# A change to a kernel

A Trainium2 kernel in raw Bass. Each change is traced through the code before it is run; then its result is given, and at the end why.

## The inputs

From the reference program:

~~~python
D_MODEL = 1024
BATCH = 1
SEQ = 1024
DEPTH = 1
DEC_BATCH = 1
DEC_SEQ = 64
PAST_LEN = 512
CHUNK = 64
D_MIX = D_MODEL
RW_WIDTH = D_MIX // 2
RW_HD = 64
RW_HEADS = RW_WIDTH // RW_HD
RW_W_RANK = 64
RW_A_RANK = 64
RW_G_RANK = 128
RW_COLS = 3 * RW_WIDTH + RW_W_RANK + RW_A_RANK + RW_G_RANK
RW_GN_EPS = 64e-5
DA_WIDTH = D_MIX - RW_WIDTH
DA_HEADS = 4
DA_HD = 64
DA_VD = 2 * DA_HD
DA_COLS = 3 * DA_WIDTH
DA_SCALE = 1.0 / math.sqrt(DA_HD)
ROT_DIM = DA_HD // 4
ROPE_THETA = 500000.0
Q_BLOCK = 128
IN_COLS = RW_COLS + DA_COLS
PEER_HEADS = 8
PEER_NKEYS = 128
PEER_N = PEER_NKEYS * PEER_NKEYS
PEER_DK = 256
PEER_HALF = PEER_DK // 2
PEER_TOPK = 16
PEER_BLOCK = 128
LN_EPS = 1e-5
ALPHA = (2.0 * DEPTH) ** 0.25
BETA = (8.0 * DEPTH) ** -0.25
kernel_name = 'hymba_rwkv7_diffattn_peer_stream_step'
~~~

The reference program's inputs, by name, type and shape:

~~~text
x_prompt: float32 [1, 1024, 1024]
x_sample: float32 [1, 64, 1024]
cache_k: float32 [1, 1, 512, 4, 128]
cache_v: float32 [1, 1, 512, 4, 128]
state_wkv: float32 [1, 1, 8, 64, 64]
state_shift: float32 [1, 1, 1, 1792]
ln_in_g: float32 [1024]
ln_in_b: float32 [1024]
w_in: float32 [1, 1024, 3328]
shift_mu: float32 [1, 1792]
rw_w0: float32 [1, 512]
rw_w2: float32 [1, 64, 512]
rw_a0: float32 [1, 512]
rw_a2: float32 [1, 64, 512]
rw_g2: float32 [1, 128, 512]
rw_kk: float32 [1, 512]
rw_ka: float32 [1, 512]
rw_rk: float32 [1, 8, 64]
rw_lnx_g: float32 [1, 512]
rw_lnx_b: float32 [1, 512]
da_lq1: float32 [1, 64]
da_lk1: float32 [1, 64]
da_lq2: float32 [1, 64]
da_lk2: float32 [1, 64]
da_subln_g: float32 [1, 128]
w_out: float32 [1, 1024, 1024]
ln1_g: float32 [1, 1024]
ln1_b: float32 [1, 1024]
peer_wq: float32 [1, 1024, 2048]
peer_subkeys: float32 [1, 8, 2, 128, 128]
peer_u: float32 [1, 16384, 1024]
peer_v: float32 [1, 16384, 1024]
ln2_g: float32 [1, 1024]
ln2_b: float32 [1, 1024]
~~~

## The kernel

This version passes the check below. Parts that the changes do not touch are left out, as marked.

~~~python
from contextlib import ExitStack
import math
import numpy as np
import concourse.bass as bass
from concourse import mybir
F32 = mybir.dt.float32
I32 = mybir.dt.int32
U32 = mybir.dt.uint32
ALU = mybir.AluOpType
ACT = mybir.ActivationFunctionType
AX = mybir.AxisListType
P = 128
D = 1024
KT = D // P
SEQ, DEC, PAST = 1024, 64, 512
CH = 64
HD = 64
RW = 512
NJ = RW // P
RW_COLS = 1792
DA = 512
ROT = 16
# ... lines 23 to 28 left out
PH, NK, TOPK = 8, 128, 16
SLOTS = PH * TOPK
SEG = 256
NCH = SEG // CH
NT = SEG // P
# ... lines 34 to 37 left out
QUAD = 32
EIGHTH = 8
MU, W0, A0, KKW, KAW, RKW, LXG, LXB, SHIFT, SUBG = 0, 14, 18, 22, 26, 30, 34, 38, 42, 56
NPAR = 57
ROW_A, ROW_B = 4, 12
NCAND = ROW_A * TOPK + ROW_B * 4
NBLOCK = P + HD + 2 * P + 2 * CH + CH + 6 * CH + SEG + TOPK + QUAD + NPAR + P
LOW = -3.0e38
class Segment:
    def __init__(self, n, sample, start, width):
        self.n, self.sample, self.start, self.width = n, sample, start, width
        self.rows = min(width, P)
        self.tiles = (width + P - 1) // P
        self.chunks = width // CH
        self.last = sample or start + width == SEQ
# ... lines 53 to 71 stand in the diff
def merged(s):
    out = stage("embed", 1, [("main", "embed", s, 0)])[0]
    for j in range(NJ):
        *r, a = stage("pair", 1, [("main", k, s, j) for k in ("rwkv", "levels", "chunks")] + [("attn", "attn", s, j)])
        r = [x for y in r for x in y]
        late = len(r) - 4
        places = [0, 1, 2, 3] + [3 + (late - 3) * (i + 1) // (len(a) - 4) for i in range(len(a) - 4)]
# ... lines 79 to 86 stand in the diff
    return SLOTS // folds(g)
# ... lines 88 to 90 left out
    return sum(u_pieces(x) for x in range(g))
# ... lines 92 to 97 left out
def pieces_before(g):
    return sum(v_pieces(x) for x in range(g))
def fills(g):
    return QUAD // EIGHTH
# ... lines 102 to 109 stand in the diff
        return [("raw", 5, 0.5), ("shifted", 1, 4), ("decay", 1, 3), ("grams", 1, 2)]
    if kind == "levels":
        return [("level", 1.2, 0.7)] * 5
    if kind == "chunks":
        return [("p1", 0.7, 0.6), ("u", 0.7, 0.6), ("state", 0.7, 0.6)] * s.chunks + [("mean", 1, 1), ("variance", 1, 1.5), ("end", 1, 2)]
    if kind == "attn":
        steps = [("qkv", 4, 0.5), ("rope", 1, 1.5)]
        for t in range(s.tiles):
            n = len(maps(s, t))
# ... lines 119 to 127 stand in the diff
    left_v = [(q, c) for q in range(v_pieces(g - 1)) for c in range(2)] if g > 0 else []
# ... lines 129 to 153 left out
def ring_homes():
    wide_from = pieces_before(len(TILES) - 2) + BESIDE
    times = [0, 0, u_before(len(TILES)) // 2, u_before(len(TILES)) // 2]
    last, homes = [None] * 4, []
    for n in range(pieces_before(len(TILES))):
        half = n % 2 if n < wide_from else (n - wide_from) % 4
        times[half] += 1
        homes.append((half, times[half], last[half]))
        last[half] = n
    return homes
# ... lines 164 to 175 stand in the diff
            at = end
    for g in range(SEGMENTS[-1].first_tile, len(TILES) + 1):
        order += alternate(g)
    return order
class Tally:
    def __init__(self, eng, own):
        self.eng, self.own, self.seen, self.made = eng, own, {}, 0
    def next(self, sem, n=1):
        self.seen[sem.name] = self.seen.get(sem.name, 0) + n
        self.eng.wait_ge(sem, self.seen[sem.name])
    def rounds(self, sem, n=1):
# ... lines 187 to 189 left out
    def link(self, ins):
        self.made += 1
        ins.then_inc(self.own, 1)
        self.eng.wait_ge(self.own, self.made)
# ... lines 194 to 196 left out
def build(nc, ins, outs):
# ... lines 198 to 200 left out
    with ctx:
# ... lines 202 to 215 left out
        ident = part(P)
# ... lines 217 to 225 left out
        par = part(NPAR)
# ... lines 227 to 235 left out
        lora_wa = sb("lora_wa", [P, RW])
        lora_g = sb("lora_g", [P, RW])
        rope = sb("rope", [P, len(TILES), ROT])
        ln2 = sb("ln2", [P, 2, D])
        hT = sb("hT", [P, KT, SEG])
        mixT = sb("mixT", [P, KT, SEG])
        wts = sb("wts", [P, 2, KT, 3 * P])
        wl_al = sb("wl_al", [P, SEG])
        gate_in = sb("gate_in", [P, SEG])
# ... lines 245 to 248 left out
        idx_t = sb("idx_t", [P, 2, NT, P], I32)
        ring_u = sb("ring_u", [P, ROWS, D])
        ring_v = sb("ring_v", [P, ROWS, D])
        h1 = sb("h1", [P, 4, D])
# ... lines 253 to 261 left out
        top = [0]
        def carve(*shape):
# ... lines 264 to 268 left out
                return a
# ... lines 270 to 285 stand in the diff
        delta = carve(SEG)
        lw = carve(SEG)
        cum = carve(SEG)
        cumx = carve(SEG)
        a_t = carve(SEG)
# ... lines 291 to 294 left out
        top[0] = 0
# ... lines 296 to 301 left out
        top[0] = early_end
        rkv = carve(3, SEG)
        g_t = carve(SEG)
# ... lines 305 to 332 left out
        top[0] = 2 * NCAND + SLOTS * TOPK
# ... lines 334 to 336 left out
        qsT = carve(2, SEG)
        shift_rows = carve(P)[0:14, :]
        assert top[0] <= 3000
        top[0] = 3000
        scores = carve(NT, 2 * PH, NK)
        v16 = carve(NT, 2 * PH, TOPK)
        i16f = carve(2 * PH, TOPK)
        work = carve(NK)
        t16 = carve(NT, PH, TOPK)
# ... lines 346 to 351 left out
        top[0] = 0
        cand = carve(2, NCAND)
        hot = carve(SLOTS, TOPK)
        top[0] = 8900
        i16 = carve(NT, 2 * PH, TOPK).bitcast(U32)
        pos = carve(NT, PH, TOPK).bitcast(U32)
        posb = carve(4, PH * TOPK).bitcast(U32)
        skT = carve(2 * PH, NK)
        idx_f = carve(NT, SLOTS)
        top[0] = 9600
        lam_work = carve(HD)
        lam_in = carve(4, HD)
        pm = ctx.enter_context(nc.psum_tensor("pm", [P, 6, 512], F32))
# ... lines 365 to 376 left out
        S = {n: sem(n) for n in names}
# ... lines 378 to 381 left out
        def enter(eng, me, kind, s, j):
            place = {"embed": 0, "rwkv": 1 + j, "attn": 1, "project": 1 + NJ}[kind]
            attn = NJ * s.n + {"embed": 0, "rwkv": 0, "attn": j, "project": NJ}[kind]
            for other in ("sp", "act", "pe", "dve"):
                if other != me:
                    eng.wait_ge(S["bar_" + other], PER_SEG_MAIN * s.n + place + 1)
                    if attn:
                        eng.wait_ge(S["abar_" + other], attn)
        def leave(eng, me, chain="main"):
# ... lines 391 to 397 left out
        def interleave(mixing, u_part, v_part, extra):
            for kind, g, arg in order:
# ... lines 400 to 403 left out
                elif kind == "v":
                    v_part(g, *arg)
# ... lines 406 to 416 stand in the diff
            return slice(c * CH, c * CH + CH)
        def halves():
            return (slice(0, HD), slice(HD, P))
# ... lines 420 to 425 stand in the diff
            return range(3 * j, min(3 * j + 3, 2 * PH))
# ... lines 427 to 430 left out
        SETS = []
        for s in SEGMENTS:
# ... lines 433 to 444 stand in the diff
        def _(sp):
            tl = Tally(sp, None)
            loaded = [0]
# ... lines 448 to 454 stand in the diff
            sp.sem_inc(S["bar_sp"], 1)
            sp_steps = []
            for s in SEGMENTS:
# ... lines 458 to 464 stand in the diff
                    if s.n > 0:
                        tl.next(S["keys_found"])
                        load_set(set_number("embed", s, 0) + 1)
                    for t in range(s.tiles):
                        sp.dma_start(x_in[0:s.rows, t, :], x_rows(s, t)).then_inc(S[f"x_in{t}"], 16)
                        if t == 0:
                            for i, name in enumerate(("ln_in_g", "ln_in_b")):
                                sp.dma_start(ln_mix[:, i, :], ins[name].partition_broadcast(P)).then_inc(S["lnm_in"], 16)
# ... lines 473 to 482 left out
                    sp.sem_inc(S["bar_sp"], 1)
# ... lines 484 to 488 left out
                        sp.sem_inc(S["bar_sp"], 1)
# ... lines 490 to 497 left out
                        sp.sem_inc(S["bar_sp"], 1)
                elif kind == "attn":
# ... lines 500 to 508 left out
                    for t in range(s.tiles):
                        tl.next(S["roped"])
                        r = slice(s.start + t * P, s.start + t * P + s.rows)
                        sp.dma_start(out_k[0, 0, r, j, :], qk[0:s.rows, t, P:2 * P]).then_inc(S["kv_stored"], 16)
                        sp.dma_start(out_v[0, 0, r, j, :], vals[0:s.rows, s.past // P + t, :]).then_inc(S["kv_stored"], 16)
                    tl.next(S["kv_stored"], 32 * s.tiles)
                    tl.next(S["qkT_read"], 2 * s.tiles)
                    if not s.sample:
                        sp.dma_start(kt_d[j, :, s.past:s.past + s.width], keysT[:, s.past:s.past + s.width]).then_inc(S["kt_stored"], 16)
# ... lines 518 to 528 stand in the diff
                    if s.sample:
# ... lines 530 to 547 stand in the diff
            pool.memset(spread_w[:, :, :, :, :].rearrange("p a b c d -> p (a b c d)"), 0.0)
# ... lines 549 to 598 left out
        def _(act):
# ... lines 600 to 624 left out
            def extra(kind, g):
# ... lines 626 to 631 left out
                elif kind == "close":
# ... lines 633 to 635 left out
                    if g > 0:
# ... lines 637 to 642 stand in the diff
                        enter(act, "act", kind, s, j)
                        for t in range(s.tiles):
                            tl.next(S["mv"])
                            act.activation(sd1[0:s.rows], mv1[0:s.rows, 1:2], ACT.Sqrt, bias=eps_ln[0:s.rows, :]).then_inc(S["sd"], 1)
                            for i in range(2):
                                tl.next(S["t_full"])
                                act.activation(hT[:, 4 * i:4 * i + 4, sl(s, t)],
# ... lines 650 to 655 stand in the diff
# ... lines 656 to 658 left out
                        act.activation(gate_in[:, 0:s.width], gate_in[:, 0:s.width], ACT.Sigmoid)
# ... lines 660 to 676 stand in the diff
# ... lines 677 to 728 left out
                    elif kind == "attn":
# ... lines 730 to 743 left out
                        for t in range(s.tiles):
# ... lines 745 to 769 left out
                            act.activation(rms[0:r], ss[0:r], ACT.Sqrt, bias=eps_ln[0:r, :], scale=1.0 / P).then_inc(S["rms_ready"], 1)
                            yield "probs"
                            tl.next(S["oT_full"])
                            act.activation(mixT[:, NJ + j, sl(s, t)], pm[:, 4, P:P + r], ACT.Copy, scale=sub_scale[:, :]).then_inc(S["oT_read"], 1)
                            yield "out"
# ... lines 775 to 784 stand in the diff
                                tl.next(S["t_full"])
                                act.activation(hT[:, 4 * i:4 * i + 4, sl(s, t)],
                                               pm[:, 4 + i, :].rearrange("p (k n) -> p k n", n=P)[:, :, 0:s.rows],
# ... lines 788 to 807 stand in the diff
                            tl.next(S["shift_full"])
                            act.activation(shift_rows, pm[0:14, 4, 0:P], ACT.Copy).then_inc(S["shift_read"], 1)
                    elif kind == "topk":
                        tl.next(S["max_exp"])
                        act.activation(t16[0:s.rows, j], t16[0:s.rows, j], ACT.Exp).then_inc(S["exp_ready"], 1)
# ... lines 813 to 823 stand in the diff
# ... lines 824 to 827 left out
        def _(pe):
# ... lines 829 to 831 left out
            pe.sem_inc(S["bar_pe"], 1)
            def dense(out, lhs, rhs, more=False):
# ... lines 834 to 842 stand in the diff
                                         ident[0:s.rows, 0:s.rows])
                    x.then_inc(S["t_full"], 1)
# ... lines 845 to 873 left out
            def extra(kind, g):
                if kind == "open" and g > 0:
# ... lines 876 to 881 left out
                    else:
# ... lines 883 to 888 stand in the diff
                        enter(pe, "pe", kind, s, j)
# ... lines 890 to 897 stand in the diff
                            dense(pm[:, 2 + x, 0:s.width], lambda k: column(k0, x)[:, k, :], lambda k: hT[:, k, 0:s.width]
                                  ).then_inc(S["lora_full"], 1)
                        leave(pe, "pe")
# ... lines 901 to 917 stand in the diff
# ... lines 918 to 969 left out
                    elif kind == "chunks":
# ... lines 971 to 996 left out
                        if s.last:
# ... lines 998 to 1008 stand in the diff
                        k0 = set_number("attn", s, j)
                        pe.wait_ge(S[f"w{k0 % 2}"], weights_in(k0))
                        for t in range(s.tiles):
                            dense(pm[0:s.rows, 3 + t, 0:3 * P], lambda k: hT[:, k, sl(s, t)],
                                  lambda k: wts[:, k0 % 2, k, :]).then_inc(S["qkv_full"], 1)
# ... lines 1014 to 1024 left out
                        for t in range(s.tiles):
# ... lines 1026 to 1054 left out
                            pe.transpose(pm[:, 4, P:P + r], o_s[0:r], ident[0:r, 0:r]).then_inc(S["oT_full"], 1)
                            yield "out"
                        tl.next(S["oT_read"])
# ... lines 1058 to 1121 stand in the diff
            interleave({c: mixing(STEPS[c]) for c in STEPS}, u_part, v_part, extra)
        @block.vector
        def _(v):
# ... lines 1125 to 1139 left out
            def layer_norm(x, stats, mv, sd, r, gain, said, dev, ready, src=None):
                src = x if src is None else src
# ... lines 1142 to 1149 left out
            def shift(dst, src, w, mu, kept, tmp):
                tl.link(v.tensor_copy(src[:, 0:1], kept))
# ... lines 1152 to 1157 stand in the diff
                    row, slot = n % HALVES * PIECE + k, q * PIECE + k
# ... lines 1159 to 1186 left out
            def mixing(steps):
                for kind, s, j in steps:
# ... lines 1189 to 1203 left out
                    elif kind == "rwkv":
# ... lines 1205 to 1208 left out
                        if s.n == 0 and j == 0:
                            v.wait_ge(S["late_in"], 16 * 7)
# ... lines 1211 to 1217 stand in the diff
                            if x == 1:
# ... lines 1219 to 1280 left out
                    elif kind == "attn":
# ... lines 1282 to 1319 left out
                            yield "out"
# ... lines 1321 to 1332 stand in the diff
                            layer_norm(h1[0:s.rows, g % 4, :], st3, mv3, sd3, s.rows, ln_mix, S["mv"], S["sd"], S["h_ready"],
# ... lines 1334 to 1367 stand in the diff
                        p_flat = pos[0:r, t].rearrange("p h k -> p (h k)")
# ... lines 1369 to 1401 left out
def top16(v, tl, x, work, values, places):
    tl.link(v.max(values[:, 0:8], x))
    tl.link(v.max_index(places[:, 0:8], values[:, 0:8], x))
    tl.link(v.match_replace(work, values[:, 0:8], x, LOW))
    tl.link(v.max(values[:, 8:16], work))
    tl.link(v.max_index(places[:, 8:16], values[:, 8:16], work))
# ... lines 1408 to 1412 left out
    half = ROT // 2
    pos = np.concatenate([np.arange(SEQ), PAST + np.arange(DEC)]).astype(np.float32)
    inv = np.power(np.float32(THETA), -np.arange(half, dtype=np.float32) * np.float32(2.0 / ROT)).astype(np.float32)
    ang = pos[:, None] * inv[None, :]
    both = np.concatenate([np.cos(ang), np.sin(ang)], 1).astype(np.float32)
# ... lines 1418 to 1422 left out
    sets = [w_in[:, 3 * RW:3 * RW + 2 * P]]
# ... lines 1424 to 1441 left out
    parts = [np.eye(P), r == t, same, same / HD] + causal + [first] + lower
# ... lines 1443 to 1452 left out
    arrays, ins = {}, {}
    for name in _INS:
        arrays[f"in_{name}"] = np.ascontiguousarray(inputs[name])
        ins[name] = nc.dram_tensor(f"in_{name}", arrays[f"in_{name}"].shape, F32, kind="ExternalInput").ap()
# ... lines 1457 to 1465 left out
        ins[name] = nc.dram_tensor(f"in_{name}", arrays[f"in_{name}"].shape, F32, kind="ExternalInput").ap()
# ... lines 1467 to 1470 left out
~~~

## The check

Each version is built for the chip and then run in the instruction-level simulator with its race detector on. The run must end, and the outputs must be finite and agree with the reference within bounds. A version can fail by a data race, a semaphore race, a deadlock, NaN or inf, wrong values, a read of memory that it has not written, or a refusal by the build. The simulator fills memory that was never written with NaN and refuses most reads of bytes that still belong to an earlier tile. The race detector takes semaphore waits and drains, with what follows from them, as order. Queue order serves between TensorE's matmuls and transposes, except in the row-tile case below; on another engine it does not order a compute instruction's write after an earlier compute instruction's read, whatever the distance. It also counts as data races, when nothing orders them, two engines on one PSUM bank and 32-partition quadrant, reads included; two matmuls from different row tiles of one tiling mode into one bank and quadrant; and two Pool instructions in which different Q7 cores both read or both write the same 16 partitions, the cores being counted from each operand's start partition. A wait on an engine's compute instruction covers its earlier compute instructions. Most reads of SBUF or PSUM bytes last written under another tensor's name are refused, padding included.

## Change 1, to the kernel above

~~~diff
--- before.py
+++ after.py
@@ -53,19 +53,25 @@
         self.past = PAST if sample else start
         self.first_tile = n * NT
         self.pos = (SEQ if sample else start)
+        self.passes = [[t] for t in range(self.tiles)] if n == 0 else [list(range(self.tiles))]
 SEGMENTS = [Segment(i, False, i * SEG, SEG) for i in range(SEQ // SEG)] + [Segment(SEQ // SEG, True, 0, DEC)]
 TILES = [(s, t) for s in SEGMENTS for t in range(s.tiles)]
 def main_steps(s):
     steps = [("embed", s, 0)]
     for j in range(NJ):
         steps += [("rwkv", s, j), ("levels", s, j), ("chunks", s, j)]
-    steps += [("project", s, 0), ("query", s, 0)]
-    steps += [("topk", s, t) for t in range(s.tiles)]
-    return steps
+    return steps + [x for part in closing(s) for x in part]
+def closing(s):
+    if len(s.passes) == 1:
+        return [("project", s, 0), ("norm", s, 0), ("query", s, 0)] + [("topk", s, t) for t in range(s.tiles)], []
+    return ([("project", s, 0), ("norm", s, 0), ("query", s, 0), ("project", s, 1), ("topk", s, 0)],
+            [("norm", s, 1), ("query", s, 1), ("topk", s, 1)])
+def pass_number(s, i):
+    return sum(len(x.passes) for x in SEGMENTS[:s.n]) + i
 def maps(s, t):
     return [(0, 1)] if s.past + t * P + s.rows <= 512 else [(0,), (1,)]
 def stage(name, n, parts):
-    out = [[((chain, x[0]), x[1], x[2]) for x in cuts(kind, s)] for chain, kind, s, j in parts]
+    out = [[((chain, x[0]), x[1], x[2]) for x in cuts(kind, s, j)] for chain, kind, s, j in parts]
     all_u, all_v = (sum(x[i] for y in out for x in y) for i in (1, 2))
     u, v = BUDGET[name]
     return [[(x[0], x[1] / all_u * u / n, x[2] / all_v * v / n) for x in y] for y in out]
@@ -79,8 +85,19 @@
         for i, x in enumerate(r):
             out.append(x)
             out += [y for y, at in zip(a, places) if at == i]
-    out += stage("project", 1, [("main", "project", s, 0)])[0] + stage("query", 1, [("main", "query", s, 0)])[0]
-    return out + [x for t in range(s.tiles) for x in stage("topk", s.tiles, [("main", "topk", s, t)])[0]]
+    return out + closed(s, 0)
+def closed(s, part):
+    out = []
+    for kind, _, j in closing(s)[part]:
+        n = s.tiles if kind == "topk" else len(s.passes)
+        if kind == "project" and len(s.passes) == 1:
+            both = stage("project", 1, [("main", "project", s, j), ("main", "norm", s, j)])
+            out += both[0] + both[1]
+        elif kind in ("query", "topk"):
+            out += stage(kind, n, [("main", kind, s, j)])[0]
+        elif len(s.passes) > 1:
+            out += stage("project", n * 3, [("main", kind, s, j)])[0]
+    return out
 def folds(g):
     return P // TILES[g][0].rows
 def u_slots(g):
@@ -102,8 +119,9 @@
 def block_pieces(g):
     return v_pieces(g) // fills(g)
 STEPS = {"main": [x for s in SEGMENTS for x in main_steps(s)], "attn": [("attn", s, j) for s in SEGMENTS for j in range(NJ)]}
+FIRST_ROUND = 0.42
 BUDGET = {"embed": (0.065, 0.09), "pair": (0.67 / NJ, 0.54 / NJ), "project": (0.135, 0.055), "query": (0.085, 0.13), "topk": (0.045, 0.185)}
-def cuts(kind, s):
+def cuts(kind, s, j):
     if kind == "embed":
         return [("tile", 1, 2)] * s.tiles + [("lora", 4, 0.5), ("end", 0.5, 2)]
     if kind == "rwkv":
@@ -119,9 +137,11 @@
             steps += [("scores", 1 / n, 0.5 / n), ("max", 0.7 / n, 1 / n)] * n + [("probs", 1.5, 0.5), ("out", 1, 0.7)]
         return steps + [("end", 0.5, 0.5)]
     if kind == "project":
-        return [("set", 1, 0.7)] * KT + [("tile", 0.5, 2)] * s.tiles
+        return [("set", 1, 0.7)] * KT
+    if kind == "norm":
+        return [("tile", 0.5, 2)] * len(s.passes[j])
     if kind == "query":
-        return [("query", 1, 1)] * (2 * PH) + [("keys", 0.5, 2)] * s.tiles
+        return [("query", 1, 1)] * (2 * PH) + [("keys", 0.5, 1)]
     return [("ranks", 1, 1), ("first", 1, 2), ("second", 1, 2)]
 def spread(g, mixes):
     left_u = [(q, part) for q in range(u_pieces(g)) for part in range(2)] if g < len(TILES) else []
@@ -164,12 +184,12 @@
 def plan():
     order = [("mix", None, x[0]) for x in merged(SEGMENTS[0])]
     for s in SEGMENTS[:-1]:
-        mixes = merged(SEGMENTS[s.n + 1])
+        mixes = closed(s, 1) + merged(SEGMENTS[s.n + 1])
         rounds = range(s.first_tile, s.first_tile + s.tiles)
         share, at, half = [x[1] / sum(y[1] for y in mixes) + x[2] / sum(y[2] for y in mixes) for x in mixes], 0, 0.0
         for g in rounds:
             end = at
-            while end < len(mixes) and (g == rounds[-1] or half < 2.0 * (g - rounds[0] + 1) / s.tiles):
+            while end < len(mixes) and (g == rounds[-1] or half < 2.0 * (FIRST_ROUND if g == 0 else (g - rounds[0] + 1) / s.tiles)):
                 half += share[end]
                 end += 1
             order += spread(g, mixes[at:end])
@@ -270,16 +290,16 @@
             names = "abcd"[:len(shape)]
             kw = {c: v for c, v in zip(names[1:], shape[1:])}
             return a.rearrange(f"p ({' '.join(names)}) -> p {' '.join(names)}", **kw)
-        top[0] = 3000
+        top[0] = 3000 + NT * D
         ln_mix = carve(2, D)
         top[0] = 0
         st1 = carve(2, 6)
         mv1 = carve(2)
         sd1 = carve(1)
+        top[0] = 4200
         raw2 = carve(2, SEG + 1)
         dif = carve(SEG)
-        assert top[0] <= 3000
-        top[0] = 3000 + 2 * D
+        top[0] = 3000
         x_in = carve(NT, D)
         top[0] = 0
         raw = carve(3, SEG + 1)
@@ -406,11 +426,15 @@
                 else:
                     extra(kind, g)
             assert all(next(x, None) is None for x in mixing.values())
+        def head_bank(t, c):
+            return 2 + t + 2 * (c // 2 % 2)
         def score_map(s, t, c):
             nk = s.past + t * P + s.rows
             if len(maps(s, t)) == 1:
                 return pm[0:s.rows, 3 + c, 0:nk]
             return pm[0:s.rows, 3:5, :].rearrange("p a n -> p (a n)")[:, 0:nk]
+        def columns(s, i):
+            return slice(s.passes[i][0] * P, s.passes[i][-1] * P + s.rows)
         def sl(s, t):
             return slice(t * P, t * P + s.rows)
         def cols(s, c):
@@ -420,6 +444,7 @@
         def x_rows(s, t):
             src = ins["x_sample"] if s.sample else ins["x_prompt"]
             return src[0, s.start + t * P:s.start + t * P + s.rows, :]
+        RAW = ((1, 0), (2, 2), (0, 1))
         def column(k, x):
             return wts[:, k % 2, :, x * P:(x + 1) * P]
         def queries(j):
@@ -433,12 +458,10 @@
             SETS.append(("embed", 0))
             for j in range(NJ):
                 SETS += [("rwkv", j), ("attn", j)]
-            SETS += [("out", i) for i in range(3)] + [("q", i) for i in range(6)]
-        PER_SEG = 2 * NJ + 1 + 9
-        def set_number(kind, s, j):
-            base = s.n * PER_SEG
-            return base + {"embed": 0, "rwkv": 1 + 2 * j, "attn": 2 + 2 * j, "out": 2 * NJ + 1 + j,
-                           "q": 2 * NJ + 4 + j}[kind]
+            SETS += ([("out", i) for i in range(3)] + [("q", i) for i in range(6)]) * len(s.passes)
+        HOME = {x: i for i, x in enumerate(SETS[:2 * NJ + 1 + 9])}
+        def set_number(kind, s, j, i=0):
+            return s.n * (2 * NJ + 1) + 9 * pass_number(s, i if kind in ("out", "q") else 0) + HOME[kind, j]
         def weights_in(k):
             return 16 * (k // 2 + 1)
         @block.sync
@@ -448,7 +471,7 @@
             def load_set(k):
                 if k < len(SETS):
                     n = set_width(*SETS[k])
-                    src = ins["sets"][k % PER_SEG, :, 0:KT * n].rearrange("p (k n) -> p k n", n=n)
+                    src = ins["sets"][HOME[SETS[k]], :, 0:KT * n].rearrange("p (k n) -> p k n", n=n)
                     sp.dma_start(wts[:, k % 2, :, 0:n], src).then_inc(S[f"w{k % 2}"], 16)
             sp.dma_start(block_in[:, :], ins["block"]).then_inc(S["const_in"], 16)
             sp.dma_start(lam_in[:, :, :], ins["lams"].rearrange("p (a b) -> p a b", b=HD)).then_inc(S["const_in"], 16)
@@ -458,7 +481,8 @@
                 sp_steps.append(("embed", s, 0))
                 for j in range(NJ):
                     sp_steps += [("rwkv", s, j), ("attn", s, j), ("chunks", s, j)]
-                sp_steps += [("project", s, 0), ("query", s, 0)]
+                for i in range(len(s.passes)):
+                    sp_steps += [("project", s, i), ("query", s, i)]
             for kind, s, j in sp_steps:
                 out_k, out_v = (k_s, v_s) if s.sample else (k_p, v_p)
                 if kind == "embed":
@@ -518,11 +542,12 @@
                         tl.next(S["kt_stored"], 16)
                     sp.sem_inc(S["abar_sp"], 1)
                 elif kind == "project":
-                    enter(sp, "sp", kind, s, j)
-                    for i, name in enumerate(("ln1_g", "ln1_b")):
-                        sp.dma_start(ln_mix[:, i, :], ins[name][0].partition_broadcast(P)).then_inc(S["lnm_in"], 16)
-                    sp.dma_start(skT[:, :, :], ins["subkeys"].rearrange("p (c n) -> p c n", n=NK)).then_inc(S["sk_in"], 16)
-                    base = set_number("out", s, 0)
+                    if j == 0:
+                        enter(sp, "sp", kind, s, j)
+                        for i, name in enumerate(("ln1_g", "ln1_b")):
+                            sp.dma_start(ln_mix[:, i, :], ins[name][0].partition_broadcast(P)).then_inc(S["lnm_in"], 16)
+                        sp.dma_start(skT[:, :, :], ins["subkeys"].rearrange("p (c n) -> p c n", n=NK)).then_inc(S["sk_in"], 16)
+                    base = set_number("out", s, 0, j)
                     for i in range(3):
                         tl.next(S["wset"])
                         load_set(base + i + 2)
@@ -530,18 +555,19 @@
                         sp.wait_ge(S["h_ready"], 2 * len(TILES))
                         sp.dma_start(h1[s.rows:2 * s.rows, s.first_tile % 4, :], h1[0:s.rows, s.first_tile % 4, :]).then_inc(S["h1_twin"], 16)
                 elif kind == "query":
-                    base = set_number("q", s, 0)
+                    base = set_number("q", s, 0, j)
                     for i in range(6):
                         n = len(queries(i))
                         tl.next(S["q_full"], n)
-                        if i >= 0 and i < 5:
+                        if i < 5 or j + 1 < len(s.passes):
                             load_set(base + i + 2)
                     if s.last:
                         dst = sh_s if s.sample else sh_p
                         tl.next(S["shift_read"])
                         sp.dma_start(dst[0, 0, 0].rearrange("(c p) -> c p", p=P), shift_rows).then_inc(S["shift_stored"], 16)
                         tl.next(S["shift_stored"], 16)
-                    sp.sem_inc(S["bar_sp"], 1)
+                    if j + 1 == len(s.passes):
+                        sp.sem_inc(S["bar_sp"], 1)
         @block.gpsimd
         def _(pool):
             tl = Tally(pool, S["own_pool"])
@@ -637,6 +663,11 @@
                         rows = TILES[g - 1][0].rows
                         tl.next(S["mv2s"])
                         act.activation(sd2[0:rows, :], mv2[0:rows, 1:2], ACT.Sqrt, bias=eps_ln[0:rows, :]).then_inc(S["sd2s"], 1)
+            def turned(s, t):
+                act.wait_ge(S["idx_turned"], s.first_tile + s.tiles)
+                if s.n >= 2:
+                    act.wait_ge(S["v_summed"], pieces_before(SEGMENTS[s.n - 1].first_tile))
+                act.activation(idx_t[:, s.n % 2, t, 0:s.rows], pm[:, 5, t * P:t * P + s.rows], ACT.Copy).then_inc(S["idx_t_ready"], 1)
             def mixing(steps):
                 for kind, s, j in steps:
                     if kind == "embed":
@@ -650,6 +681,9 @@
                                                pm[:, i, :].rearrange("p (k n) -> p k n", n=P)[:, :, 0:s.rows],
                                                ACT.Copy).then_inc(S["t_read"], 1)
                             yield "tile"
+                        if s.n > 0:
+                            for t in range(SEGMENTS[s.n - 1].tiles):
+                                turned(SEGMENTS[s.n - 1], t)
                         for x in range(2):
                             tl.next(S["lora_full"])
                             act.activation(raw2[:, x, 1:1 + s.width], pm[:, 2 + x, 0:s.width], ACT.Copy).then_inc(S["lora_read"], 1)
@@ -660,17 +694,17 @@
                         leave(act, "act")
                         yield "end"
                     elif kind == "rwkv":
+                        w = s.width
+                        for x, bank in RAW:
+                            tl.next(S["raw_full"])
+                            act.activation(raw[:, x, 1:1 + w], pm[:, bank, 0:w], ACT.Copy).then_inc(S["raw_read"], 1)
                         enter(act, "act", kind, s, j)
-                        w = s.width
-                        for x in (1, 0, 2):
-                            tl.next(S["raw_full"])
-                            act.activation(raw[:, x, 1:1 + w], pm[:, x, 0:w], ACT.Copy).then_inc(S["raw_read"], 1)
                         tl.next(S["lo_full"])
-                        act.activation(lw[:, 0:w], pm[:, 1, 0:w], ACT.Sigmoid, bias=par[:, W0 + j:W0 + j + 1]).then_inc(S["lo_sig"], 1)
+                        act.activation(lw[:, 0:w], pm[:, 0, 0:w], ACT.Sigmoid, bias=par[:, W0 + j:W0 + j + 1]).then_inc(S["lo_sig"], 1)
                         tl.next(S["lo_full"])
-                        act.activation(a_t[:, 0:w], pm[:, 0, 0:w], ACT.Sigmoid, bias=par[:, A0 + j:A0 + j + 1]).then_inc(S["lo_sig"], 1)
+                        act.activation(a_t[:, 0:w], pm[:, 2, 0:w], ACT.Sigmoid, bias=par[:, A0 + j:A0 + j + 1]).then_inc(S["lo_sig"], 1)
                         tl.next(S["lo_full"])
-                        act.activation(g_t[:, 0:w], pm[:, 2, 0:w], ACT.Copy).then_inc(S["lo_sig"], 1)
+                        act.activation(g_t[:, 0:w], pm[:, 1, 0:w], ACT.Copy).then_inc(S["lo_sig"], 1)
                         yield "raw"
                         yield "shifted"
                         tl.next(S["cum_ready"])
@@ -775,10 +809,12 @@
                         leave(act, "act", "attn")
                         yield "end"
                     elif kind == "project":
-                        enter(act, "act", kind, s, j)
+                        if j == 0:
+                            enter(act, "act", kind, s, j)
                         for n in range(KT):
                             yield "set"
-                        for t in range(s.tiles):
+                    elif kind == "norm":
+                        for t in s.passes[j]:
                             tl.next(S["mv"])
                             act.activation(sd3[0:s.rows], mv3[0:s.rows, 1:2], ACT.Sqrt, bias=eps_ln[0:s.rows, :]).then_inc(S["sd"], 1)
                             for i in range(2):
@@ -788,20 +824,20 @@
                                                ACT.Copy).then_inc(S["t_read"], 1)
                             yield "tile"
                     elif kind == "query":
+                        n, own = pass_number(s, j) * 2 * PH, columns(s, j)
                         for c in range(2 * PH):
                             tl.next(S["q_full"])
                             if c >= 2:
-                                act.wait_ge(S["qs_full"], s.n * 2 * PH + c - 1)
-                            act.activation(qsT[:, c % 2, 0:s.width], pm[:, c % 2, 0:s.width], ACT.Copy).then_inc(S["q_read"], 1)
-                            if c % 4 == 3:
-                                act.wait_ge(S["qs_full"], s.n * 2 * PH + c + 1)
-                                for t in range(s.tiles):
-                                    x = act.activation(scores[0:s.rows, t, c - 3:c + 1, :],
-                                                       pm[0:s.rows, 2 + t, :].rearrange("p (c n) -> p c n", n=NK), ACT.Copy)
+                                act.wait_ge(S["qs_full"], n + c - 1)
+                            act.activation(qsT[:, c % 2, own], pm[:, c % 2, own], ACT.Copy).then_inc(S["q_read"], 1)
+                            if c % 2 == 1:
+                                act.wait_ge(S["qs_full"], n + c + 1)
+                                for t in s.passes[j]:
+                                    x = act.activation(scores[0:s.rows, t, c - 1:c + 1, :],
+                                                       pm[0:s.rows, head_bank(t, c), 0:2 * NK].rearrange("p (c n) -> p c n", n=NK), ACT.Copy)
                                 x.then_inc(S["qs_read"], 1)
                             yield "query"
-                        for t in range(s.tiles):
-                            yield "keys"
+                        yield "keys"
                         if s.last:
                             if s.sample:
                                 act.wait_ge(S["shift_stored"], 16)
@@ -813,11 +849,8 @@
                         yield "ranks"
                         yield "first"
                         g = s.first_tile + j
-                        act.wait_ge(S["idx_turned"], g + 1)
-                        if s.n >= 2:
-                            act.wait_ge(S["v_summed"], pieces_before(SEGMENTS[s.n - 1].first_tile))
-                        act.activation(idx_t[:, s.n % 2, j, 0:s.rows], pm[:, 5, 0:s.rows], ACT.Copy).then_inc(S["idx_t_ready"], 1)
                         if s.sample:
+                            turned(s, j)
                             act.activation(idx[:, s.n % 2, j, 0:u_slots(g)], pm[:, 4, 0:u_slots(g)], ACT.Copy)
                             act.activation(gates[:, s.n % 2, j, 0:u_slots(g)], pm[:, 4, P:P + u_slots(g)], ACT.Copy).then_inc(S["folded"], 1)
                         yield "second"
@@ -834,9 +867,9 @@
                 for k in range(KT):
                     x = pe.matmul(out, lhs(k), rhs(k), start=(k == 0), stop=(k == KT - 1 and not more))
                 return x
-            def transpose_tile(s, t, src, bank):
+            def transpose_tile(s, t, src, bank, later):
                 for i in range(2):
-                    if t > 0:
+                    if later:
                         tl.next(S["t_read"])
                     for k in range(4):
                         x = pe.transpose(pm[:, bank + i, k * P:k * P + s.rows], src[0:s.rows, (4 * i + k) * P:(4 * i + k + 1) * P],
@@ -883,6 +916,10 @@
                         for h in halves():
                             x = pe.matmul(pacc[h, 0, 0:rows], wgt[h, 0:u_slots(g - 1)], ident[h, h], start=True, stop=True, skip_group_check=True)
                     x.then_inc(S["weight_turned"], 1)
+            def raw_row(s, j, x, bank):
+                k = set_number("rwkv", s, j)
+                pe.wait_ge(S[f"w{k % 2}"], weights_in(k))
+                dense(pm[:, bank, 0:s.width], lambda n: column(k, x)[:, n, :], lambda n: hT[:, n, 0:s.width]).then_inc(S["raw_full"], 1)
             def mixing(steps):
                 for kind, s, j in steps:
                     if kind == "embed":
@@ -890,8 +927,14 @@
                         k0 = set_number("embed", s, 0)
                         for t in range(s.tiles):
                             tl.next(S["h_ready"])
-                            transpose_tile(s, t, x_in[:, t, :], 0)
+                            transpose_tile(s, t, x_in[:, t, :], 0, t > 0)
                             yield "tile"
+                        if s.n > 0:
+                            old = SEGMENTS[s.n - 1]
+                            for t in range(old.tiles):
+                                pe.wait_ge(S["idx_ready"], old.first_tile + t + 1)
+                                x = pe.transpose(pm[:, 5, t * P:t * P + old.rows], idx_f[0:old.rows, t, :], ident[0:old.rows, 0:old.rows])
+                            x.then_inc(S["idx_turned"], old.tiles)
                         tl.next(S["t_read"], 2)
                         pe.wait_ge(S[f"w{k0 % 2}"], weights_in(k0))
                         for x in range(2):
@@ -901,17 +944,17 @@
                         yield "lora"
                         yield "end"
                     elif kind == "rwkv":
+                        w = s.width
+                        if j == 0:
+                            if s.n == 0:
+                                pe.wait_ge(S["late_in"], 16 * 7)
+                            tl.next(S["lora_read"], 2)
+                            for x, bank in RAW:
+                                raw_row(s, j, x, bank)
                         enter(pe, "pe", kind, s, j)
-                        w = s.width
-                        k0 = set_number("rwkv", s, j)
-                        if s.n == 0 and j == 0:
-                            pe.wait_ge(S["late_in"], 16 * 7)
-                        pe.wait_ge(S[f"w{k0 % 2}"], weights_in(k0))
-                        for x in (1, 0, 2):
-                            dense(pm[:, x, 0:w], lambda k: column(k0, x)[:, k, :], lambda k: hT[:, k, 0:w]).then_inc(S["raw_full"], 1)
                         c = slice(j * P, (j + 1) * P)
-                        for bank, m, x in ((1, lora_wa[0:64, c], wl_al[0:64, 0:w]), (0, lora_wa[64:128, c], wl_al[64:128, 0:w]),
-                                           (2, lora_g[:, c], gate_in[:, 0:w])):
+                        for bank, m, x in ((0, lora_wa[0:64, c], wl_al[0:64, 0:w]), (2, lora_wa[64:128, c], wl_al[64:128, 0:w]),
+                                           (1, lora_g[:, c], gate_in[:, 0:w])):
                             tl.next(S["raw_read"])
                             pe.matmul(pm[:, bank, 0:w], m, x, start=True, stop=True).then_inc(S["lo_full"], 1)
                         yield "raw"
@@ -998,11 +1041,23 @@
                             for h in halves():
                                 x = pe.matmul(pm[h, 0, 0:HD], st[h], ident[h, h], start=True, stop=True)
                             x.then_inc(S["out_full"], 1)
+                        elif j + 1 < NJ:
+                            raw_row(s, j + 1, *RAW[0])
                         yield "mean"
                         tl.next(S["ysq_ready"])
                         pe.matmul(pm[:, 1, 0:w], mean2[:, :], sq[:, 0:w], start=True, stop=True).then_inc(S["var_full"], 1)
                         leave(pe, "pe")
+                        if not s.last and j + 1 < NJ:
+                            raw_row(s, j + 1, *RAW[1])
                         yield "variance"
+                        if s.last:
+                            tl.next(S["out_read"])
+                            if j + 1 < NJ:
+                                raw_row(s, j + 1, *RAW[0])
+                                raw_row(s, j + 1, *RAW[1])
+                        tl.next(S["ysd"])
+                        if j + 1 < NJ:
+                            raw_row(s, j + 1, *RAW[2])
                         yield "end"
                     elif kind == "attn":
                         enter(pe, "pe", kind, s, j)
@@ -1058,64 +1113,65 @@
                         leave(pe, "pe", "attn")
                         yield "end"
                     elif kind == "project":
-                        enter(pe, "pe", kind, s, j)
+                        if j == 0:
+                            enter(pe, "pe", kind, s, j)
                         for i in range(3):
-                            k0 = set_number("out", s, i)
+                            k0 = set_number("out", s, i, j)
                             pe.wait_ge(S[f"w{k0 % 2}"], weights_in(k0))
                             for n in range(3 * i, min(3 * i + 3, KT)):
-                                for t in range(s.tiles):
+                                for t in s.passes[j]:
                                     out = pm[0:s.rows, 2 * t + n // 4, (n % 4) * P:(n % 4 + 1) * P]
                                     dense(out, lambda k: mixT[:, k, sl(s, t)], lambda k: column(k0, n % 3)[:, k, :], True)
                                     x = pe.matmul(out, hT[:, n, sl(s, t)], scaled[:, :], start=False, stop=True)
                                 if n == min(3 * i + 2, KT - 1):
                                     x.then_inc(S["wset"], 1)
                                 yield "set"
-                        for t in range(s.tiles):
+                    elif kind == "norm":
+                        for t in s.passes[j]:
                             tl.next(S["h_ready"])
-                            transpose_tile(s, t, h1[:, (s.first_tile + t) % 4, :], 4)
+                            transpose_tile(s, t, h1[:, (s.first_tile + t) % 4, :], 4, t > s.passes[j][0])
                             yield "tile"
                         tl.next(S["t_read"], 2)
                     elif kind == "query":
                         def query(c):
-                            k0 = set_number("q", s, c // 3)
+                            k0 = set_number("q", s, c // 3, j)
                             if c % 3 == 0:
                                 pe.wait_ge(S[f"w{k0 % 2}"], weights_in(k0))
-                            dense(pm[:, c % 2, 0:s.width], lambda k: column(k0, c % 3)[:, k, :], lambda k: hT[:, k, 0:s.width]
-                                  ).then_inc(S["q_full"], 1)
+                            dense(pm[:, c % 2, own], lambda k: column(k0, c % 3)[:, k, :], lambda k: hT[:, k, own]).then_inc(S["q_full"], 1)
+                        own = columns(s, j)
                         query(0)
                         for c in range(2 * PH):
                             if c + 1 < 2 * PH:
                                 query(c + 1)
                             tl.next(S["q_read"])
-                            if c % 4 == 0:
-                                tl.next(*((S["qs_read"], 1) if c > 0 else (S["sk_in"], 16)))
-                            for t in range(s.tiles):
-                                x = pe.matmul(pm[0:s.rows, 2 + t, (c % 4) * NK:(c % 4 + 1) * NK], qsT[:, c % 2, sl(s, t)], skT[:, c, :],
+                            if c == 0 and j == 0:
+                                tl.next(S["sk_in"], 16)
+                            if c % 2 == 0 and c >= 4:
+                                tl.next(S["qs_read"])
+                            for t in s.passes[j]:
+                                x = pe.matmul(pm[0:s.rows, head_bank(t, c), (c % 2) * NK:(c % 2 + 1) * NK], qsT[:, c % 2, sl(s, t)], skT[:, c, :],
                                               start=True, stop=True, skip_group_check=True)
                             x.then_inc(S["qs_full"], 1)
                             yield "query"
-                        for t in range(s.tiles):
-                            yield "keys"
-                        tl.next(S["qs_read"])
+                        yield "keys"
+                        tl.next(S["qs_read"], 2)
                         if s.last:
                             pe.transpose(pm[0:14, 4, 0:P], prev[:, 1 if s.sample else 0, :], ident[:, :]).then_inc(S["shift_full"], 1)
                     elif kind == "topk":
-                        for cut in cuts(kind, s)[:-1]:
+                        for cut in cuts(kind, s, j)[:-1]:
                             yield cut[0]
                         g = s.first_tile + j
-                        pe.wait_ge(S["idx_ready"], g + 1)
-                        if j > 0:
-                            pe.wait_ge(S["idx_t_ready"], g)
-                        x = pe.transpose(pm[:, 5, 0:s.rows], idx_f[0:s.rows, j, :], ident[0:s.rows, 0:s.rows])
                         if s.sample:
                             n = u_slots(g)
+                            pe.wait_ge(S["idx_ready"], g + 1)
+                            pe.transpose(pm[:, 5, 0:s.rows], idx_f[0:s.rows, j, :], ident[0:s.rows, 0:s.rows])
                             for f, h in enumerate(halves()):
                                 pe.matmul(pm[h, 4, 0:n], ident[0:s.rows, 0:s.rows], idx_f[0:s.rows, j, f * n:(f + 1) * n], start=True, stop=True,
                                           skip_group_check=True)
                             for f, h in enumerate(halves()):
                                 x = pe.matmul(pm[h, 4, P:P + n], ident[0:s.rows, 0:s.rows], gates[0:s.rows, s.n % 2, j, f * n:(f + 1) * n],
                                               start=True, stop=True, skip_group_check=True)
-                        x.then_inc(S["idx_turned"], 1)
+                            x.then_inc(S["idx_turned"], 1)
                         yield "second"
                         if j == s.tiles - 1:
                             leave(pe, "pe")
@@ -1152,6 +1208,18 @@
                 tl.link(v.tensor_tensor(tmp[:, 0:w], src[:, 0:w], src[:, 1:w + 1], ALU.subtract))
                 tl.link(v.scalar_tensor_tensor(dst, tmp[:, 0:w], mu, src[:, 1:w + 1], ALU.mult, ALU.add))
                 tl.link(v.tensor_copy(kept, src[:, w:w + 1]))
+            def best(s, t, h):
+                r, c = s.rows, 2 * h
+                for x in range(c, c + 2):
+                    top16(v, tl, scores[0:r, t, x, :], work[0:r, :], v16[0:r, t, x, :], i16[0:r, t, x, :])
+                s1, s2 = v16[0:r, t, c, :], v16[0:r, t, c + 1, :]
+                left = cand[0:r, 0, 0:ROW_A * TOPK].rearrange("p (a b) -> p a b", a=ROW_A)
+                rest = cand[0:r, 0, ROW_A * TOPK:NCAND].rearrange("p (a b) -> p a b", a=ROW_B)
+                tl.link(v.tensor_tensor(left, s1[:, 0:ROW_A, None].to_broadcast([r, ROW_A, TOPK]),
+                                        s2[:, None, :].to_broadcast([r, ROW_A, TOPK]), ALU.add))
+                tl.link(v.tensor_tensor(rest, s1[:, ROW_A:TOPK, None].to_broadcast([r, ROW_B, 4]),
+                                        s2[:, None, 0:4].to_broadcast([r, ROW_B, 4]), ALU.add))
+                top16(v, tl, cand[0:r, 0, :], work[0:r, 0:NCAND], t16[0:r, t, h, :], pos[0:r, t, h, :])
             def u_part(g, q, part):
                 n = u_before(g) + q
                 for k in range(part * PIECE // 2, (part + 1) * PIECE // 2):
@@ -1211,7 +1279,7 @@
                         def chunked(x):
                             return x.rearrange("p (c t) -> p c t", t=CH)
                         yield "raw"
-                        for x in (1, 0, 2):
+                        for x, bank in RAW:
                             tl.next(S["raw_read"])
                             c = 4 * x + j
                             shift(rkv[:, x, 0:w], raw[:, x, :], w, par[:, MU + c:MU + c + 1], prev[:, which, c:c + 1], delta)
@@ -1321,12 +1389,15 @@
                         leave(v, "dve", "attn")
                         yield "end"
                     elif kind == "project":
-                        enter(v, "dve", kind, s, j)
+                        if j == 0:
+                            enter(v, "dve", kind, s, j)
                         for n in range(KT):
                             yield "set"
-                        tl.next(S["lnm_in"], 32)
+                    elif kind == "norm":
+                        if j == 0:
+                            tl.next(S["lnm_in"], 32)
                         tl.next(S["wset"], 3)
-                        for t in range(s.tiles):
+                        for t in s.passes[j]:
                             g = s.first_tile + t
                             if g >= 4:
                                 v.wait_ge(S["y_stored"], 16 * (g - 3))
@@ -1334,34 +1405,23 @@
                                        pm[0:s.rows, 2 * t:2 * t + 2, :].rearrange("p a n -> p (a n)"))
                             yield "tile"
                     elif kind == "query":
-                        r = s.rows
-                        def best(t, c):
-                            for x in range(c, c + 4):
-                                top16(v, tl, scores[0:r, t, x, :], work[0:r, :], v16[0:r, t, x, :], i16[0:r, t, x, :])
-                            one = v16[0:r, t, c:c + 4].rearrange("p (h c) k -> p h c k", c=2)
-                            s1, s2 = one[:, :, 0, :], one[:, :, 1, :]
-                            left = cand[0:r, :, 0:ROW_A * TOPK].rearrange("p h (a b) -> p h a b", a=ROW_A)
-                            rest = cand[0:r, :, ROW_A * TOPK:NCAND].rearrange("p h (a b) -> p h a b", a=ROW_B)
-                            tl.link(v.tensor_tensor(left, s1[:, :, 0:ROW_A, None].to_broadcast([r, 2, ROW_A, TOPK]),
-                                                    s2[:, :, None, :].to_broadcast([r, 2, ROW_A, TOPK]), ALU.add))
-                            tl.link(v.tensor_tensor(rest, s1[:, :, ROW_A:TOPK, None].to_broadcast([r, 2, ROW_B, 4]),
-                                                    s2[:, :, None, 0:4].to_broadcast([r, 2, ROW_B, 4]), ALU.add))
-                            for h in range(2):
-                                top16(v, tl, cand[0:r, h, :], work[0:r, 0:NCAND], t16[0:r, t, c // 2 + h, :], pos[0:r, t, c // 2 + h, :])
                         for c in range(2 * PH):
-                            if c % 4 == 0 and c > 0:
+                            if c % 2 == 0 and c > 0:
                                 tl.next(S["qs_read"])
-                            if c >= 4 and c % 2 == 0 and c % 4 // 2 < s.tiles:
-                                best(c % 4 // 2, c - 4 - c % 4)
+                                best(s, s.passes[j][0], c // 2 - 1)
+                            elif c > 1 and len(s.passes[j]) > 1:
+                                best(s, s.passes[j][1], c // 2 - 1)
                             yield "query"
                         tl.next(S["qs_read"])
-                        for t in range(s.tiles):
-                            best(t, 2 * PH - 4)
-                            if t == s.tiles - 1:
-                                v.sem_inc(S["keys_found"], 1)
-                            yield "keys"
+                        best(s, s.passes[j][0], PH - 1)
+                        if s.passes[j] == [s.tiles - 1]:
+                            v.sem_inc(S["keys_found"], 1)
+                        yield "keys"
                     elif kind == "topk":
                         r, t = s.rows, j
+                        if t > 0 and len(s.passes) == 1:
+                            best(s, t, PH - 1)
+                            v.sem_inc(S["keys_found"], 1)
                         tl.link(v.tensor_copy(i16f[0:r], i16[0:r, t]))
                         tl.link(v.tensor_copy(hmax[0:r], t16[0:r, t, :, 0]))
                         tl.told(v.tensor_tensor(t16[0:r, t], t16[0:r, t], hmax[0:r, :, None].to_broadcast([r, PH, TOPK]), ALU.subtract), S["max_exp"])
~~~

### Trace

1. Hunks in order.
- `passes`, `closing`, `pass_number`: segment 0 closes in two passes, [0] and [1]. Segments 1-3 keep one pass [0,1], the sample [0].
- `closed`, `cuts(kind, s, j)`, `FIRST_ROUND`, `plan`: the step order. Part two of segment 0's closing moves into round 0.
- Carving: `ln_mix` and `x_in` swap, `raw2`/`dif` go to 4200.
- `head_bank`, `columns`, `RAW`, `SETS`, `HOME`, `set_number`: banks and weight-set numbers.
- SP: project and query per pass.
- ACT: `turned` in the next embed, raw copies above `enter`, scores every two columns.
- PE: `raw_row` early, idx transposes in embed, `norm` split from project.
- DVE: `best` per head, `keys_found` moved.

2. Step lists. Segment 0: project 0, norm 0, query 0, project 1, topk 0 | norm 1, query 1, topk 1. `merged` ends with `closed(s, 0)`, and `plan` puts `closed(s, 1)` before `merged` of segment 1, which is the order of `main_steps`. Yields: project 8 "set", norm one "tile" per tile of the pass, query 16 "query" plus one "keys". PE, ACT and DVE all print these counts. Callers of `cuts` in left-out lines cannot be inspected.

3. Weight sets. SETS has 9 + 18 = 27 entries for segment 0 and 18 for each later one. `set_number("out", s0, 0, 1)` = 0 + 9 + 9 = 18; embed of segment 1 = 9 + 18 + 0 = 27. Pass 0's q base is 12: i=4 loads 18, i=5 loads 19, allowed by `j + 1 < len(s.passes)`. Project 1 then loads 20, 21, 22, and query 1 (base 21) loads 23 to 27. `keys_found` loads 28. No set is skipped or doubled, and each slot is refilled after `q_full` or `wset` of its last reader.

4. Arena. `x_in` is 3000..5048, `ln_mix` 5048..7096, `scores` 3000..7096 with tile 0 in the first half. Does query 0 destroy `ln_mix`, which norm 1 still reads? ACT writes `scores[..., t, ...]` only for `t in s.passes[j]`, so t=0 stays below 5048. Query 1 writes t=1 over `ln_mix`, after h_ready, transposes, t_read and q_full: ordered after the DVE reads.
The next `x_in` and ln_in loads wait for `keys_found`. In segment 0 it follows `best(s, 1, 7)` in query 1; in segments 1-3 it follows `best(s, 1, 7)` at topk 1; in the sample it follows query. Once per segment, after the last read of scores, each linked by `tl.link`.

5. `raw2` 4200..4714 and `dif` to 4970 lie over `x_in` tile 1. ACT writes `raw2` after `lora_full`, whose matmul PE issues after all x_in transposes; the Trainium skill's TensorE page states that matmuls complete in program order. DVE's x_in work precedes h_ready. Closed by `lora_full`.

6. Query semaphores, pass p with n = 16p. PE takes `qs_read` at c = 4, 6, ..., 14 (6 waits) plus 2 at the end: 8. ACT increments at c = 1, 3, ..., 15: 8. DVE waits at c = 2, ..., 14 (7) plus one: 8. At c=4 PE needs count 1, the copy of c=0,1 out of the same bank, as `c // 2 % 2` repeats. ACT waits `n + c + 1` before its copy; at c=15 that is n+16, so pass 1 reuses `qsT` safely.

7. Banks in segment 0. Pass 0: project 0,1; transposes 4,5; heads `head_bank(0, c)` 2,4. Project 1 writes 2,3 after `tl.next(S["qs_read"], 2)`. Norm 1 transposes into 4,5, last read under that wait. Heads of tile 1 use 3,5, after h_ready (bank 3) and t_read (bank 5). `later` is false for t=1 in pass 1; the pass-0 norm already took its two t_read, so counts balance. Project 1 reads `hT` of tile 1 columns, while norm 0 wrote tile 0 columns only.

8. `wset`: 3 per pass; DVE norm waits 3 per pass, SP 1+1+1. `lnm_in` and `sk_in` are taken only at j == 0 and loaded only at j == 0. Enter for project also only at j == 0, and SP's bar only at the last pass, so bar counts hold.

9. Index turning. PE writes bank 5 in embed of s+1 and adds `old.tiles` = 2; ACT's `turned` waits first_tile + tiles: 2, 4, 6, 8. The sample adds 1 and waits 9. Both are in embed before its leave, so attention's use of bank 5 comes after. `idx_f` lies at 12228..12484, beyond everything embed writes. Overwrite of `idx_t[s.n % 2]` is held by `v_summed`. Could the later moment stall v work? v of tile 0 belongs to round 1; round 0 carries mixing up to 0.84 of 2.0, and norm, query, topk and embed together are a small part of that. Later, embed opens each round pair, before v of that segment. Pool's lines are left out, so any prefetch there stays unchecked.

10. raw_row. Is bank order consistent? RAW gives x=1→0, x=2→2, x=0→1. ACT copies in that order; PE then writes lo into 0, 2, 1, each after one `raw_read`; ACT reads 0 as `lw`, 2 as `a_t`, 1 as `g_t`. DVE loops over RAW too. For j=0, `lora_read` 2 frees bank 2, and `t_read` frees 0 and 1.
For j+1: bank 0 is written where `out_full` was written on last segments; bank 2 after `ysq_ready`; bank 1 after `ysd`, the consumer of the variance. On last segments `out_read` comes first. The mean's bank lies in left-out lines.

11. ACT's raw copies for j+1 now precede `enter`, into arena 0..771. Does DVE still read there at the end of chunks j? For j=0 embed only has st1/mv1/sd1 at 0..15, done before h_ready, and DVE's shift works at 4200. For j>0 the second carving at `top[0] = 0` (lines 296 to 301) is left out; which of its buffers DVE reads after `ysd` is not visible. This is the weakest point, but no printed line shows an overlap.

12. `best` uses `cand[0:r, 0]` 4-D slices reduced to 3-D, width 64 + 48 = 112 = NCAND, and `work` is 128 wide. `topk` 0 reads t16, pos and i16 of tile 0, untouched by the later `best(s, 1, 7)`. Legal operands.

13. Weighing: counts, sets, banks and arena halves close on printed lines. The riskiest new access is the early raw write and its banks, held by `raw_full`, `ysq_ready` and `ysd`; a race over the hidden overlay in step 11 would be the most likely fault, a stall through hidden Pool order the next. The forecast is a pass.

Verdict before the run: it passes the check (chance of passing: 69 in 100).

### Result

The version passed the check. It also gave the right result on a Trainium2 chip.

## Why change 1 passed

A near version failed with a data race:

~~~text
PsumBankConflict: PSUM bank conflict (core 0): Activation READ(pm) and the earlier PE WRITE(pm) both use PSUM bank 5, partitions 0-31, and nothing orders them: the earlier instruction is PE instruction #1750 and engine Activation is only synchronized with PE instructions through #1749.
Prior Instruction I-13455 :  PE Matmult wait:S[idx_ready]>=2 out=[dt.float32@pm_set+2688:[[3072, 128], [1, 128]]] in=[dt.float32@block_in_set:[[1513, 128], [1, 128]], dt.float32@arena_set+12356:[[12560, 128], [1, 128]]] start_tensor_calc=True stop_tensor_calc=True is_transpose=True tile_size=(128, 128) tile_position=(0, 0)  update:S[idx_turned]++1
[cut]
~~~

From that version to this one:

~~~diff
--- before.py
+++ after.py
@@ -665,5 +665,5 @@
                         act.activation(sd2[0:rows, :], mv2[0:rows, 1:2], ACT.Sqrt, bias=eps_ln[0:rows, :]).then_inc(S["sd2s"], 1)
             def turned(s, t):
-                act.wait_ge(S["idx_turned"], s.first_tile + t + 1)
+                act.wait_ge(S["idx_turned"], s.first_tile + s.tiles)
                 if s.n >= 2:
                     act.wait_ge(S["v_summed"], pieces_before(SEGMENTS[s.n - 1].first_tile))
@@ -934,6 +934,6 @@
                             for t in range(old.tiles):
                                 pe.wait_ge(S["idx_ready"], old.first_tile + t + 1)
-                                pe.transpose(pm[:, 5, t * P:t * P + old.rows], idx_f[0:old.rows, t, :], ident[0:old.rows, 0:old.rows]
-                                             ).then_inc(S["idx_turned"], 1)
+                                x = pe.transpose(pm[:, 5, t * P:t * P + old.rows], idx_f[0:old.rows, t, :], ident[0:old.rows, 0:old.rows])
+                            x.then_inc(S["idx_turned"], old.tiles)
                         tl.next(S["t_read"], 2)
                         pe.wait_ge(S[f"w{k0 % 2}"], weights_in(k0))
~~~

The change moves the idx transposes of a finished segment into the next `embed`. Both tiles go to one bank: `pm[:, 5, t * P:t * P + old.rows]`, columns 0 and 128. The old code handled one tile at a time, with `pe.wait_ge(S["idx_t_ready"], g)` before tile 1's transpose.

Two lines now keep ACT out of bank 5 until PE has finished: `x.then_inc(S["idx_turned"], old.tiles)`, attached to the last transpose, and `act.wait_ge(S["idx_turned"], s.first_tile + s.tiles)`. For segment 0 both amount to 2. TensorE matmuls complete in program order (skill page), so that increment covers tile 0 too.

The near version incremented per tile and waited for `s.first_tile + t + 1`. Its message names output offset 2688 = 5*512 + 128 and `idx_ready>=2`: tile 1's transpose, #1750. ACT was ordered only through #1749, so its read of tile 0 could meet that write. Disjoint columns do not help. The deciding rule is in the message and in the PSUM page: two engines may not use one bank and 32-partition quadrant unordered.

The page "Trainium Kernel Development and Optimization" says compute semaphores increment by 1; this code adds 2, and both simulator and chip accepted it.

The trace in hindsight. No step that carries the verdict is false, but step 9's "small part" is an understatement: by `BUDGET`, norm, query, topk and embed come to about 0.36 of the 0.84, which still fits in round 0. Step 9 decided the case, but only in part: its waits "2, 4, 6, 8" and 9 recount correctly from `s.first_tile + s.tiles`, and it places bank 5 before attention. It never asks whether ACT could read tile 0's columns while PE writes tile 1's in the same bank, and step 13 names the early raw write as the riskiest access instead.

Step 11 rests on the left-out second carving, step 9 on unseen Pool lines and on the left-out `spread` order, and step 10 on the hidden bank of the mean. The pass settles these three doubts as far as the simulator reaches; the right result on the chip is a separate observation.

To carry over. When a change puts several tiles' PE outputs side by side in one PSUM bank, check that the reading engine waits for the last write into that bank, not merely for the write of the columns it reads, or that PE waits for that read before its next write into the bank.
